# A change to a kernel

A Trainium2 kernel in raw Bass. Each change is traced through the code before it is run; then its result is given, and at the end why.

## The inputs

From the reference program:

~~~python
D_MODEL = 1024
BATCH = 1
SEQ = 1024
DEPTH = 2
DEC_BATCH = 8
DEC_SEQ = 8
PAST_LEN = 4096
PAGE_SIZE = 128
HEAD_DIM = 64
A_HEADS = 8
A_KV_HEADS = 2
A_GROUP = A_HEADS // A_KV_HEADS
A_WINDOW = 128
A_Q = A_HEADS * HEAD_DIM
A_KV = A_KV_HEADS * HEAD_DIM
B_WIDTH = D_MODEL // 2
CONV_WIDTH = 3
C_WIDTH = D_MODEL // 2
POOL_WINDOWS = (2, 4, 8, 16)
C_GROUPS = len(POOL_WINDOWS)
C_GROUP_WIDTH = C_WIDTH // C_GROUPS
POOL_MAX = max(POOL_WINDOWS)
D_HEADS = 8
D_QKV = D_HEADS * HEAD_DIM
D_BRANCHES = ((128, 1), (512, 4), (2048, 16))
D_WINDOW_MAX = max(w for w, _ in D_BRANCHES)
EVEN_IN = A_Q + 2 * A_KV + 3 * B_WIDTH
EVEN_MIX = A_Q + B_WIDTH
ODD_IN = C_WIDTH + 3 * D_QKV
ODD_MIX = C_WIDTH + D_QKV
D_MLP = 4 * D_MODEL
N_EVEN = (DEPTH + 1) // 2
N_ODD = DEPTH // 2
DEEPNORM_ALPHA = (2 * DEPTH) ** 0.25
DEEPNORM_BETA = (8 * DEPTH) ** -0.25
LN_EPS = 1e-5
kernel_name = "hybrid_swa_conv_pool_dilated_step"
~~~

The reference program's inputs, by name, type and shape:

~~~text
x_prompt: float32 [1, 1024, 1024]
x_sample: float32 [8, 8, 1024]
cache_a_k: float32 [1, 8, 128, 2, 64]
cache_a_v: float32 [1, 8, 128, 2, 64]
state_b_conv: float32 [1, 8, 2, 512]
state_c_pool: float32 [1, 8, 15, 512]
cache_d_k: float32 [1, 8, 2048, 8, 64]
cache_d_v: float32 [1, 8, 2048, 8, 64]
even_w_in: float32 [1, 1024, 2304]
even_b_in: float32 [1, 2304]
a_sinks: float32 [1, 8]
b_conv_w: float32 [1, 3, 512]
even_w_out: float32 [1, 1024, 1024]
even_b_out: float32 [1, 1024]
odd_w_in: float32 [1, 1024, 2048]
odd_b_in: float32 [1, 2048]
c_w_group: float32 [1, 4, 128, 128]
c_scale: float32 [1, 512]
odd_w_out: float32 [1, 1024, 1024]
odd_b_out: float32 [1, 1024]
mlp_w1: float32 [2, 1024, 4096]
mlp_w2: float32 [2, 4096, 1024]
ln1_g: float32 [2, 1024]
ln1_b: float32 [2, 1024]
ln2_g: float32 [2, 1024]
ln2_b: float32 [2, 1024]
~~~

## The kernel

This version passes the check below. Parts that the changes do not touch are left out, as marked.

~~~python
import numpy as np
import concourse.bass as bass
from concourse import mybir
from contextlib import ExitStack
P = 128
D_MODEL, SEQ, DEC_BATCH, DEC_SEQ = 1024, 1024, 8, 8
NS = DEC_BATCH * DEC_SEQ
NT = SEQ + NS
KC = D_MODEL // P
HD = 64
A_HEADS, A_WINDOW = 8, 128
B_WIDTH, CONV_W = 512, 3
D_HEADS = 8
D_BRANCHES = ((128, 1), (512, 4), (2048, 16))
D_WINDOW = 2048
POOL_WINDOWS = (2, 4, 8, 16)
POOL_HIST = 15
ALPHA = float(4 ** 0.25)
EPS = 1e-5
QSCALE = HD ** -0.5
NEG = -1.0e30
N_HB = 8
GROUP = ((0, 384), (384, 384), (768, 320))
TILE_COLS = P
N_TILES = 9
EVEN_IN, EVEN_OUT, MLP_TILES, ODD_IN, ODD_OUT = 18, 8, 64, 16, 8
T_EIN = 0
T_EOUT = T_EIN + EVEN_IN
T_MLP = (T_EOUT + EVEN_OUT, T_EOUT + EVEN_OUT + MLP_TILES + ODD_IN + ODD_OUT)
T_OIN = T_MLP[0] + MLP_TILES
T_OOUT = T_OIN + ODD_IN
W_TILES = T_MLP[1] + MLP_TILES
NSLOT = 4
NRAW = 2
C_EBIN = 0
C_CONV = C_EBIN + EVEN_IN
C_EBOUT = C_CONV + CONV_W * 4
C_OBIN = C_EBOUT + KC
C_CSCALE = C_OBIN + ODD_IN
C_OBOUT = C_CSCALE + 4
C_LNG = C_OBOUT + KC
C_LNB = C_LNG + 4 * KC
N_COLS = C_LNB + 4 * KC
U_EIN = 0
U_EOUT = U_EIN + 3 * EVEN_IN
U_MLP = (U_EOUT + 3 * EVEN_OUT, U_EOUT + 3 * EVEN_OUT + N_HB * 24 + 3 * ODD_IN + 12 + 3 * ODD_OUT)
U_OIN = U_MLP[0] + N_HB * 24
U_OOUT = U_OIN + 3 * ODD_IN + 12
H_UNITS = 12 * N_HB
BACK_CHUNKS = ((0, 1, 2), (3, 4, 5), (6, 7))
FRONT_AT = {8 * (g + 1) + 2 * tt: (g, tt) for g in range(3) for tt in range(3)}
SCALE_AT = {v + 2: gt for v, gt in FRONT_AT.items()}
BACK_AT = {8 * (g + 1) + 7 + p: (g, (2 * p, 2 * p + 1)) for g in range(3) for p in range(4)}
XS_IN, XS_MIX0, XS_LN0, XS_LN1, XS_MIX1, XS_LN2 = 0, 3, 6, 30, 54, 57
XS_LN = (XS_LN0, XS_LN1, XS_LN2)
NB_D = 10
KEYS_D = NB_D * P + NS
COPY_PARTS = 12
PAIRS_D = 4
STEPS_D = 8 * PAIRS_D
PER_SEQ = STEPS_D // DEC_BATCH
QB_ORDER = (7, 0, 6, 1, 5, 2, 4, 3)
N_JOBS_A = 17
def build(nc, io):
    F32, F32R = mybir.dt.float32, mybir.dt.float32r
    ALU, ACT, AX = mybir.AluOpType, mybir.ActivationFunctionType, mybir.AxisListType
    ctx = ExitStack()
    with ctx:
        place = [nc.sbuf_base + (-nc.sbuf_base) % 64]
        def at(name, shape, dtype, offset):
            return nc.alloc_sbuf_tensor_at(name, shape, dtype, offset=offset)
# ... lines 72 to 80 left out
        R = KC * NT * 4
        o_xr, o_hr, o_xs = room(R), room(R), room(2 * R)
        o_ws, o_wr, o_scr = room(NSLOT * 8192), room(NRAW * 4096), room(18432)
        X = at("X", [P, KC, NT], F32, o_xr)
        XS = at("XS", [P, 2, KC, NT], F32R, o_xs)
        HID = at("HID", [P, 2, 4, NT], F32R, o_hr)
        Y = at("Y", [P, KC, NT], F32, o_hr)
        WS = at("WS", [P, NSLOT, 2, 1024], F32R, o_ws)
        WR = at("WR", [P, NRAW, 1024], F32, o_wr)
        ZN = at("ZN", [P, 3, 1024], F32, o_scr)
        ZE = at("ZE", [P, 3, 1024], F32, o_hr)
        RT = at("RT", [P, 2, 384], F32, o_scr + 12288)
        ST = at("ST", [P, 2, 384], F32, o_scr + 15360)
        q = o_xr
        KCT = at("KCT", [P, DEC_BATCH, P], F32, q)
        VCA = at("VCA", [P, DEC_BATCH, P], F32, q + 4096)
        BAS = at("BAS", [P, 4, 192], F32, q + 8192)
        QS = at("QS", [P, DEC_BATCH, 4, DEC_SEQ], F32, q + 11264)
        VNA = at("VNA", [P, P], F32, q + 12288)
        KTA = at("KTA", [P, NT], F32, q + 3 * 4 * NT)
        VA = at("VA", [P, 8, P], F32, q + 4 * 4 * NT)
        CB = at("CB", [P, 2 + SEQ], F32, q + 21504)
        CV = at("CV", [P, NT], F32, q + 25632)
        HT = at("HT", [P, NT], F32, q + 29984)
        SMA = at("SMA", [P, 4, 256], F32, o_scr)
        PTA = at("PTA", [P, 8, P], F32, o_scr + 4096)
        BA = at("BA", [P, 2, 4, 256], F32, o_scr + 10240)
        VT0 = at("VT0", [P, 2, 384], F32, o_scr)
        KTD = at("KTD", [P, 4, NT], F32, o_xr)
        VD = at("VD", [P, 8, 512], F32, o_xr + R // 2)
        PA = at("PA", [P, 16 + SEQ], F32, o_scr)
        PB = at("PB", [P, 16 + SEQ], F32, o_scr + 4160)
        PO = at("PO", [P, NT], F32, o_scr + 8320)
        SA = at("SA", [P, DEC_BATCH, 23], F32, o_scr + 12672)
        SB = at("SB", [P, DEC_BATCH, 23], F32, o_scr + 13408)
        VT1 = at("VT1", [P, 2, 384], F32, o_scr + 14144)
        TH = at("TH", [P, 2, 2, SEQ], F32, o_ws)
        SMB = at("SMB", [P, 2, 2, SEQ], F32, o_xs)
        SML = at("SML", [P, 2, 2, SEQ // 2], F32, o_xs + 16384)
# ... lines 120 to 122 left out
        VCD = at("VCD", [P, NB_D, 512], F32, o_xs + 45056)
        PTL = at("PTL", [P, 8, P], F32, o_xs + 65536)
        PTB = at("PTB", [P, 16, P], F32, o_wr)
        SMS = at("SMS", [P, KEYS_D], F32, o_scr)
        PTS = at("PTS", [P, NB_D + 1, P], F32, o_scr + 5376)
        BS = at("BS", [P, KEYS_D], F32, o_scr + 11008)
        BNEW = at("BNEW", [P, DEC_BATCH, NS], F32, o_scr + 16384)
        QBD = at("QBD", [P, 2, 4, 32], F32, o_xr + 33792)
        IDN = small("IDN", [P, P])
        COLS = small("COLS", [P, N_COLS])
        SINK = small("SINK", [P, 12])
        RC = small("RC", [P, 4, 16])
        CS = small("CS", [P, 4, DEC_BATCH, 2 + DEC_SEQ])
        BCO = small("BCO", [P, 4, 2])
        KN = small("KN", [NS, 512])
        VN = small("VN", [NS, 512])
        US = small("US", [P, 4, DEC_BATCH, POOL_HIST + DEC_SEQ])
        UO = small("UO", [P, 4, POOL_HIST])
        BNS = small("BNS", [P, 12])
        MV = small("MV", [P, 2, 2])
        NM = small("NM", [P, 2])
        EPSC = small("EPSC", [P, 1])
        SD = small("SD", [P, 2])
        RS = small("RS", [P, 2])
        NW = small("NW", [P, 2])
        NSINK = small("NSINK", [P, 12])
        MXS = small("MXS", [P, 3])
        MNA = small("MNA", [P, 2, 2])
        MND = small("MND", [P, 4, 2])
        SMU = small("SMU", [P, 4, 2])
        RDD = small("RDD", [P, 4, 2])
        SUS = small("SUS", [P, 1])
        RDS = small("RDS", [P, 1])
        MNS = small("MNS", [P, 4])
        DS = small("DS", [P, 4])
        ES = small("ES", [P, 4])
        SUM = small("SUM", [P, 4])
        RD = small("RD", [P, 4])
        o_gw = room(2048)
        GW = at("GW", [P, 4, P], F32, o_gw)
        OS = small("OS", [P, P])
        assert place[0] <= nc.sbuf_top, (place[0], nc.sbuf_top)
        PS = ctx.enter_context(nc.psum_tensor("PS", [P, 8, 512], F32))
        def bank(b, n=512):
            return PS[:, b, 0:n]
        def sem(name):
            return ctx.enter_context(nc.semaphore(name))
# ... lines 170 to 178 left out
        p_mm, p_evac = sem("p_mm"), sem("p_evac")
        h_mm, h_evac, h_sq, hid_hi, hid_ready = sem("h_mm"), sem("h_evac"), sem("h_sq"), sem("hid_hi"), sem("hid_ready")
        x_hi, x_split, res_ready = sem("x_hi"), sem("x_split"), sem("res_ready")
        ft_mm, mv_ready, std_ready, rs_ready, zn_ready = (sem("ft_mm"), sem("mv_ready"), sem("std_ready"),
                                                          sem("rs_ready"), sem("zn_ready"))
        bt_mm, b_evac, b_hi, b_evac_odd = sem("bt_mm"), sem("b_evac"), sem("b_hi"), sem("b_evac_odd")
        dve_link, vt_mm, vt_evac = sem("dve_link"), sem("vt_mm"), sem("vt_evac")
# ... lines 186 to 196 left out
        copied, stored_a, stored_d, stored_y = sem("copied"), sem("stored_a"), sem("stored_d"), sem("stored_y")
        stored_s = sem("stored_s")
        def back_bank(l, g, k):
            return (2, 3, 6, 7)[k % 4] if (l, g) == (3, 2) else 2 + k % 2
        def rows_out(l, g):
            return ZE if (l, g) == (3, 2) else ZN
        def high_by_vector(l, g):
            return l % 2 == 0 and g > 0
        def rows_in(l, t):
            b = 0 if t % 2 else 6 if t >= 6 and l % 2 == 0 else 4
            return PS[:, b:b + 2, :].rearrange("p a b -> p (a b)")
        def col(i, n=P):
            return COLS[0:n, i:i + 1]
        def tile_rows(t):
            return NS if t == N_TILES - 1 else P
        def job_a(n):
            pair, qb = divmod(n, 8)
            if n == N_JOBS_A - 1:
                return 0, 0, 192, 2, 0
            return (pair, qb, P, 1, 0) if qb == 0 else (pair, qb, 2 * P, 2, (qb - 1) * P)
# ... lines 217 to 231 left out
        PIECES_S = (4, 4, 2)
        KCS = (KC0, KC1, KC2)
# ... lines 234 to 257 left out
        def _(sp):
            def weight(t, first=0):
                if t >= NRAW:
                    sp.wait_ge(w_split, t - NRAW + 1)
                sp.dma_start(WR[:, t % NRAW, :], io["w"][t, :, :]).then_inc(w_in[t % NRAW], 16)
            def weight_loop(i, t0, j):
                t = 8 * i + (t0 + j)
                sp.wait_ge(w_split, t - NRAW + 1)
                sp.dma_start(WR[:, (t0 + j) % NRAW, :],
                             io["w"][bass.ds(t, 1), :, :].rearrange("a p n -> (a p) n")).then_inc(w_in[(t0 + j) % NRAW], 16)
# ... lines 268 to 383 left out
            for g, (c0, gw) in enumerate(GROUP):
                sp.wait_ge(b_evac, 72 + 8 * (g + 1) - (4 if g == 2 else 0))
                if g == 2:
                    sp.wait_ge(b_evac_odd, 4)
                sp.dma_start(io["y"][:, :, c0:c0 + gw], X[:, :, c0:c0 + gw]).then_inc(stored_y, 16)
            sp.wait_ge(stored_y, 48)
            sp.wait_ge(stored_a, 16 * 23)
            sp.wait_ge(stored_s, 16 * 21)
            sp.wait_ge(copied, 16 * (2 + 2 * N_HB * COPY_PARTS))
        @block.gpsimd
        def _(pool):
            def rest(slot, raw, hi):
                pool.wait_ge(w_hi, hi)
                pool.tensor_tensor(WS[:, slot, 1, :], WR[:, raw, :], WS[:, slot, 0, :].bitcast(F32),
                                   ALU.subtract).then_inc(w_split, 1)
            def one(t):
                rest(t % NSLOT, t % NRAW, t + 1)
            def ln_low(l, phase, quarter):
                if quarter < 3:
                    g = phase - 2
                    c0, gw = GROUP[g]
                    for k in BACK_CHUNKS[quarter]:
                        pool.wait_ge(b_hi, 24 * l + 8 * g + k + 1)
                        pool.tensor_tensor(XS[:, 1, k, c0:c0 + gw], X[:, k, c0:c0 + gw],
                                           XS[:, 0, k, c0:c0 + gw].bitcast(F32), ALU.subtract).then_inc(x_split, 1)
            def between(l, t0):
                for j in range(4):
                    one(t0 + j)
                    ln_low(l, 2, j)
                for phase in (3, 4):
                    for j in range(4):
                        ln_low(l, phase, j)
            def mlp(l):
                t0 = T_MLP[l]
                between(2 * l, t0)
                with pool.Fori(0, N_HB - 1) as i:
                    for j in range(8):
                        t = t0 + 4 + j
                        rest(t % NSLOT, t % NRAW, 8 * i + (t + 1))
                for j in range(4):
                    one(t0 + 60 + j)
            for t in range(T_MLP[0]):
                one(t)
            mlp(0)
            between(1, T_OIN)
            for t in range(T_OIN + 4, T_MLP[1]):
                one(t)
            mlp(1)
        @block.scalar
        def _(act):
# ... lines 434 to 436 left out
            def split_high(stage, src):
                for g, (c0, gw) in enumerate(GROUP):
                    if stage == 0:
                        act.wait_ge(x_in[g], 16)
                    if stage == 1:
                        act.wait_ge(p_evac, U_EOUT - 6 + 2 * (g + 1))
                    for k in (0, KC // 2):
                        if stage == 0 and g == 0 and k:
                            act.wait_ge(x_in0b, 16)
                        act.activation(XS[:, 0, k:k + KC // 2, c0:c0 + gw], src[:, k:k + KC // 2, c0:c0 + gw],
                                       ACT.Copy).then_inc(x_hi, 1)
# ... lines 448 to 456 left out
            def ln_weave(l, v):
                if v in BACK_AT:
                    g, chunks = BACK_AT[v]
                    c0, gw = GROUP[g]
                    chunks = [k for k in chunks if (l, g) != (3, 2) or k % 2 == 0]
                    for k in chunks:
                        act.wait_ge(bt_mm, 24 * l + 8 * g + k + 1)
                        act.activation(X[:, k, c0:c0 + gw], bank(back_bank(l, g, k), gw), ACT.Identity,
                                       scale=col(C_LNG + KC * l + k), bias=col(C_LNB + KC * l + k)).then_inc(b_evac, 1)
                    for k in chunks:
                        if l < 3 and not high_by_vector(l, g):
                            act.wait_ge(b_evac, 24 * l + 8 * g + k + 1)
                            act.activation(XS[:, 0, k, c0:c0 + gw], X[:, k, c0:c0 + gw], ACT.Copy).then_inc(b_hi, 1)
                if v in SCALE_AT:
                    g, tt = SCALE_AT[v]
                    n = 9 * l + 3 * g + tt
                    r = tile_rows(3 * g + tt)
                    act.wait_ge(rs_ready, n + 1)
                    if n >= 3:
                        act.wait_ge(bt_mm, 24 * l + 8 * g - (8 if (l, g) == (3, 2) else 0))
                    act.activation(rows_out(l, g)[0:r, tt, :], rows_in(l, 3 * g + tt)[0:r, :], ACT.Identity,
                                   scale=RS[0:r, n % 2:n % 2 + 1], bias=NM[0:r, n % 2:n % 2 + 1]).then_inc(zn_ready, 1)
                if v in FRONT_AT:
                    g, tt = FRONT_AT[v]
                    n = 9 * l + 3 * g + tt
                    r = tile_rows(3 * g + tt)
                    act.wait_ge(mv_ready, n + 1)
                    act.activation(SD[0:r, n % 2:n % 2 + 1], MV[0:r, n % 2, 1:2], ACT.Sqrt,
                                   bias=EPSC[0:r, :]).then_inc(std_ready, 1)
            def v_evac(n, g, dst, last):
                act.wait_ge(vt_mm, n + 1)
                b = PS[:, 4 + n % 2, 0:384].rearrange("p (t f) -> p t f", t=3)
                if g < 2:
                    act.activation(dst, b, ACT.Copy).then_inc(vt_evac, 1)
                else:
                    act.activation(dst, b[:, 0:2, :], ACT.Copy)
                    act.activation(last, b[0:NS, 2, :], ACT.Copy).then_inc(vt_evac, 1)
# ... lines 494 to 540 left out
            def hidden_super(l, i, weave, copy):
                for g, (c0, gw) in enumerate(GROUP):
                    for j in range(4):
                        u = 4 * g + j
                        n = 12 * i + (H_UNITS * l + u)
                        if weave is not None and g < 2:
                            ln_weave(weave, 24 + 2 * u)
                        act.wait_ge(h_mm, n + 1)
                        act.activation(RT[:, u % 2, 0:gw], bank(4 + u % 2, gw), ACT.Relu).then_inc(h_evac, 1)
                        act.wait_ge(h_evac, n + 1)
                        if not (isinstance(n, int) and n < 2):
                            act.wait_ge(hid_ready, n - 1)
                        act.activation(ST[:, u % 2, 0:gw], RT[:, u % 2, 0:gw], ACT.Square).then_inc(h_sq, 1)
                        act.wait_ge(h_sq, n + 1)
                        act.activation(HID[:, 0, j, c0:c0 + gw], ST[:, u % 2, 0:gw], ACT.Copy).then_inc(hid_hi, 1)
                        cache_copy(*copy, u)
                        if weave is not None and g < 2:
                            ln_weave(weave, 24 + 2 * u + 1)
# ... lines 559 to 575 left out
            def mlp(l, name, out):
                residual(l, 0)
                residual(l, 1)
                for v in range(24):
                    ln_weave(2 * l, v)
                hidden_super(l, 0, 2 * l, (name, out, N_HB - 1))
                with act.Fori(0, N_HB - 1) as i:
                    hidden_super(l, i + 1, None, (name, out, i))
                for v in range(24):
                    ln_weave(2 * l + 1, v)
# ... lines 586 to 670 left out
            for v in range(24, 40):
                ln_weave(3, v)
        @block.vector
        def _(dve):
            links = [0]
            def link(ins):
                links[0] += 1
                ins.then_inc(dve_link, 1)
                dve.wait_ge(dve_link, links[0])
# ... lines 680 to 691 left out
            def w_high(t):
                dve.wait_ge(w_in[t % NRAW], 16 * (t // NRAW + 1))
                dve.tensor_copy(WS[:, t % NSLOT, 0, :], WR[:, t % NRAW, :]).then_inc(w_hi, 1)
# ... lines 695 to 697 left out
            def ln_weave(l, v):
                if v in BACK_AT and high_by_vector(l, BACK_AT[v][0]):
                    g, chunks = BACK_AT[v]
                    c0, gw = GROUP[g]
                    for k in chunks:
                        dve.wait_ge(b_evac, 24 * l + 8 * g + k + 1)
                        dve.tensor_copy(XS[:, 0, k, c0:c0 + gw], X[:, k, c0:c0 + gw]).then_inc(b_hi, 1)
                if v in FRONT_AT:
                    g, tt = FRONT_AT[v]
                    n = 9 * l + 3 * g + tt
                    r, e = tile_rows(3 * g + tt), slice(n % 2, n % 2 + 1)
                    FT = rows_in(l, 3 * g + tt)
                    if n >= 2:
                        dve.wait_ge(zn_ready, n - 1)
                    dve.wait_ge(ft_mm, n + 1)
                    dve.bn_stats(BNS[0:r, 0:6], FT[0:r, 0:512])
                    link(dve.bn_stats(BNS[0:r, 6:12], FT[0:r, 512:1024]))
                    dve.bn_aggr(MV[0:r, n % 2, :], BNS[0:r, :]).then_inc(mv_ready, 1)
                    dve.wait_ge(std_ready, n + 1)
                    link(dve.reciprocal(RS[0:r, e], SD[0:r, e]))
                    link(dve.scalar_tensor_tensor(out=NW[0:r, e], in0=MV[0:r, n % 2, 1:2], scalar=EPS, in1=RS[0:r, e],
                                                  op0=ALU.add, op1=ALU.mult))
                    link(dve.scalar_tensor_tensor(out=NW[0:r, e], in0=NW[0:r, e], scalar=-0.5, in1=RS[0:r, e],
                                                  op0=ALU.mult, op1=ALU.mult))
                    link(dve.scalar_tensor_tensor(out=RS[0:r, e], in0=NW[0:r, e], scalar=1.5, in1=RS[0:r, e],
                                                  op0=ALU.add, op1=ALU.mult))
                    dve.scalar_tensor_tensor(out=NM[0:r, e], in0=MV[0:r, n % 2, 0:1], scalar=-1.0, in1=RS[0:r, e],
                                             op0=ALU.mult, op1=ALU.mult).then_inc(rs_ready, 1)
            def taken(u):
                return bank(6 + u % 2)
            w_high(0)
# ... lines 729 to 880 left out
            def down_super(l, i, weave, first=False):
                for g, (c0, gw) in enumerate(GROUP):
                    for m in range(8):
                        v = 8 * g + m
                        dve.wait_ge(p_mm, 24 * i + (U_MLP[l] + v + 1))
                        if first:
                            dve.scalar_tensor_tensor(out=X[:, m, c0:c0 + gw], in0=X[:, m, c0:c0 + gw], scalar=ALPHA,
                                                     in1=taken(v)[:, 0:gw], op0=ALU.mult, op1=ALU.add).then_inc(p_evac, 1)
                        else:
                            dve.tensor_tensor(X[:, m, c0:c0 + gw], X[:, m, c0:c0 + gw], taken(v)[:, 0:gw],
                                              ALU.add).then_inc(p_evac, 1)
                        if g == 2 and m % 2 == 1:
                            if weave is None:
                                w_high_loop(i, T_MLP[l] + m // 2 + 2 * NSLOT)
                            elif l == 0:
                                w_high(T_OIN + m // 2)
                        if weave is not None:
                            ln_weave(weave, v)
            def mlp(l):
                hidden_low(l, 0, 2 * l)
                dve.wait_ge(x_split, XS_LN[2 * l] + 24)
                down_super(l, 0, None, True)
                hidden_low(l, 1, None)
                with dve.Fori(1, N_HB - 1) as i:
                    down_super(l, i, None)
                    hidden_low(l, i + 1, None)
                down_super(l, N_HB - 1, 2 * l + 1)
# ... lines 908 to 1056 left out
            for v in range(24, 40):
                ln_weave(3, v)
            c0, gw = GROUP[2]
            for k in range(1, KC, 2):
                dve.wait_ge(bt_mm, 88 + k + 1)
                dve.tensor_scalar(X[:, k, c0:c0 + gw], bank(back_bank(3, 2, k), gw), col(C_LNG + KC * 3 + k),
                                  col(C_LNB + KC * 3 + k), ALU.mult, ALU.add).then_inc(b_evac_odd, 1)
        @block.tensor
        def _(pe):
            def product(out, slot, off, nk, src, g, done, second=None, middle=None):
                c0, gw = GROUP[g]
                n = 0
                for k in range(nk):
                    if second is not None and k == nk // 2:
                        pe.wait_ge(second, 1)
                    if middle is not None and k == nk // 2:
                        middle()
                    for a, b in ((0, 0), (1, 0), (0, 1)):
                        last = pe.matmul(out[:, 0:gw], WS[:, slot, a, (off + k) * P:(off + k + 1) * P],
                                         src[:, b, k, c0:c0 + gw], start=(n == 0), stop=(n == 3 * nk - 1))
                        n += 1
                last.then_inc(done, 1)
            def unit(u, t, g, middle=None):
# ... lines 1080 to 1083 left out
                product(bank(6 + u % 2), t % NSLOT, 0, KC, XS, g, p_mm, None if u else x_split, middle)
            def ln_weave(l, v, group_done):
                if v in BACK_AT:
                    g, chunks = BACK_AT[v]
                    for k in chunks:
                        n = 24 * l + 8 * g + k
                        if k == 0:
                            pe.wait_ge(zn_ready, 9 * l + 3 * g + 3)
                        if (l, g) == (3, 2) and k >= 4:
                            pe.wait_ge(b_evac_odd if k % 2 else b_evac, (k - 3) // 2 if k % 2 else 88 + k // 2 - 1)
                        elif (l, g) == (3, 2):
                            pe.wait_ge(b_evac, 88)
                        elif n >= 2:
                            pe.wait_ge(b_evac, n - 1)
                        for tt in range(3):
                            r = tile_rows(3 * g + tt)
                            last = pe.transpose(PS[:, back_bank(l, g, k), tt * P:tt * P + r],
                                                rows_out(l, g)[0:r, tt, k * P:k * P + P],
                                                IDN[0:r, 0:r])
                        last.then_inc(bt_mm, 1)
                if v in FRONT_AT:
                    g, tt = FRONT_AT[v]
                    t = 3 * g + tt
                    r = tile_rows(t)
                    if tt == 0:
                        pe.wait_ge(p_evac, group_done[g])
                    if t >= 2:
                        pe.wait_ge(zn_ready, 9 * l + t - 1)
                    elif t == 0 and l % 2:
                        pe.wait_ge(h_evac, H_UNITS * (l + 1) // 2)
                    FT = rows_in(l, t)
                    for k in range(KC):
                        last = pe.transpose(FT[0:r, k * P:k * P + P], X[:, k, t * P:t * P + r], IDN[:, :])
                    last.then_inc(ft_mm, 1)
            def v_transpose(n, src, gw):
                if n >= 2:
                    pe.wait_ge(vt_evac, n - 1)
                for tt in range(3):
                    r = min(P, gw - tt * P)
                    last = pe.transpose(PS[0:r, 4 + n % 2, tt * P:tt * P + P], src[:, tt * P:tt * P + r], IDN[:, :])
                last.then_inc(vt_mm, 1)
# ... lines 1125 to 1237 left out
            def hidden_super(l, i, weave, done):
                t0 = T_MLP[l]
                for g in range(3):
                    if weave is not None:
                        pe.wait_ge(x_split, XS_LN[2 * l] + 8 * (g + 1))
                        if g == 0:
                            pe.wait_ge(zn_ready, 18 * l + 5)
                    for j in range(4):
                        u = 4 * g + j
                        n = 12 * i + (H_UNITS * l + u)
                        if g == 0:
                            pe.wait_ge(w_split, 8 * i + (t0 + j + 1))
                        if not (isinstance(n, int) and n < 2):
                            pe.wait_ge(h_evac, n - 1)
                        woven = weave is not None and g < 2
                        v = 24 + 2 * u
                        product(bank(4 + u % 2), (t0 + j) % NSLOT, 0, KC, XS, g, h_mm, None,
                                (lambda: ln_weave(weave, v, done)) if woven else None)
                        if woven:
                            ln_weave(weave, v + 1, done)
            def down_super(l, i, weave):
                t0 = T_MLP[l] + 4
                done = [U_MLP[l] + 24 * (N_HB - 1) + 8 * g + 8 for g in range(3)]
                for g in range(3):
                    pe.wait_ge(hid_ready, 12 * i + (H_UNITS * l + 4 * g + 4))
                    for j in range(4):
                        if g == 0:
                            pe.wait_ge(w_split, 8 * i + (t0 + j + 1))
                        for mm in range(2):
                            v = 8 * g + 2 * j + mm
                            pe.wait_ge(p_evac, 24 * i + (U_MLP[l] + v - 1))
                            product(bank(6 + v % 2), (t0 + j) % NSLOT, 4 * mm, 4, HID, g, p_mm)
                            if weave is not None:
                                ln_weave(weave, v, done)
                return done
            def mlp(l, done):
                hidden_super(l, 0, 2 * l, done)
                with pe.Fori(0, N_HB - 1) as i:
                    down_super(l, i, None)
                    hidden_super(l, i + 1, None, None)
                return down_super(l, N_HB - 1, 2 * l + 1)
# ... lines 1279 to 1422 left out
            for v in range(24, 40):
                ln_weave(3, v, done)
def slopes(n):
    return 2.0 ** (-8.0 * np.arange(1, n + 1) / n)
def dilated(dist):
    n = sum(((dist >= 0) & (dist <= w) & (dist % d == 0)).astype(np.float64) for w, d in D_BRANCHES)
    return np.where(n > 0, np.log(np.maximum(n, 1)), NEG)
# ... lines 1430 to 1439 left out
    for half in range(2):
# ... lines 1441 to 1467 left out
def kernel(x_prompt, x_sample, cache_a_k, cache_a_v, state_b_conv, state_c_pool, cache_d_k, cache_d_v,
# ... lines 1469 to 1473 left out
    A = np.asarray
    B = DEC_BATCH
# ... lines 1476 to 1482 left out
    def down_tiles(w):
        return A(w).reshape(4, P, 4, 2, P).transpose(2, 1, 3, 0, 4).reshape(4, P, 1024)
# ... lines 1485 to 1496 left out
    def columns(*vs):
        return [A(v).reshape(-1, P).T for v in vs]
    cols = np.concatenate(columns(A(even_b_in)[0][order], A(b_conv_w)[0], even_b_out, A(odd_b_in)[0][oorder], c_scale,
                                  odd_b_out, ln1_g[0], ln2_g[0], ln1_g[1], ln2_g[1],
                                  ln1_b[0], ln2_b[0], ln1_b[1], ln2_b[1]), 1)
# ... lines 1502 to 1514 left out
        gw=A(c_w_group)[0].transpose(1, 0, 2),
# ... lines 1516 to 1524 left out
    io = {k: nc.dram_tensor("in_" + k, v.shape, F32, kind="ExternalInput").ap() for k, v in ins.items()}
    io.update({k: nc.dram_tensor("out_" + k, v, F32, kind="ExternalOutput").ap() for k, v in outs.items()})
    io["spill"] = nc.dram_tensor("spill", (P, KC, NT), F32, kind="Internal").ap()
# ... lines 1528 to 1542 left out
~~~

## The check

Each version is built for the chip and then run in the instruction-level simulator with its race detector on. The run must end, and the outputs must be finite and agree with the reference within bounds. A version can fail by a data race, a semaphore race, a deadlock, NaN or inf, wrong values, a read of memory that it has not written, or a refusal by the build. The simulator fills memory that was never written with NaN and refuses most reads of bytes that still belong to an earlier tile.

## Change 1, to the kernel above

~~~diff
--- before.py
+++ after.py
@@ -23,6 +23,7 @@
 GROUP = ((0, 384), (384, 384), (768, 320))
 TILE_COLS = P
 N_TILES = 9
+LAST_C, LAST_D = (768, 192), (960, 128)
 EVEN_IN, EVEN_OUT, MLP_TILES, ODD_IN, ODD_OUT = 18, 8, 64, 16, 8
 T_EIN = 0
 T_EOUT = T_EIN + EVEN_IN
@@ -88,7 +89,7 @@
         WS = at("WS", [P, NSLOT, 2, 1024], F32R, o_ws)
         WR = at("WR", [P, NRAW, 1024], F32, o_wr)
         ZN = at("ZN", [P, 3, 1024], F32, o_scr)
-        ZE = at("ZE", [P, 3, 1024], F32, o_hr)
+        ZE = at("ZE", [P, N_TILES, 1024], F32, o_xs)
         RT = at("RT", [P, 2, 384], F32, o_scr + 12288)
         ST = at("ST", [P, 2, 384], F32, o_scr + 15360)
         q = o_xr
@@ -182,6 +183,7 @@
         ft_mm, mv_ready, std_ready, rs_ready, zn_ready = (sem("ft_mm"), sem("mv_ready"), sem("std_ready"),
                                                           sem("rs_ready"), sem("zn_ready"))
         bt_mm, b_evac, b_hi, b_evac_odd = sem("bt_mm"), sem("b_evac"), sem("b_hi"), sem("b_evac_odd")
+        d_half, zn_half = sem("d_half"), sem("zn_half")
         dve_link, vt_mm, vt_evac = sem("dve_link"), sem("vt_mm"), sem("vt_evac")
         kn_mm, kn_evac = sem("kn_mm"), sem("kn_evac")
         sa_mm, sa_min, sa_exp, sa_prob, pta_mm, pta_evac = (sem("sa_mm"), sem("sa_min"), sem("sa_exp"),
@@ -196,10 +198,10 @@
         bco_ready, uo_ready, po_ready = sem("bco_ready"), sem("uo_ready"), sem("po_ready")
         copied, stored_a, stored_d, stored_y = sem("copied"), sem("stored_a"), sem("stored_d"), sem("stored_y")
         stored_s = sem("stored_s")
-        def back_bank(l, g, k):
-            return (2, 3, 6, 7)[k % 4] if (l, g) == (3, 2) else 2 + k % 2
-        def rows_out(l, g):
-            return ZE if (l, g) == (3, 2) else ZN
+        def back_bank(k):
+            return 2 + k % 2
+        def rows_out(l, g, tt, r):
+            return ZE[0:r, 3 * g + tt, :] if l == 3 else ZN[0:r, tt, :]
         def high_by_vector(l, g):
             return l % 2 == 0 and g > 0
         def rows_in(l, t):
@@ -207,8 +209,10 @@
             return PS[:, b:b + 2, :].rearrange("p a b -> p (a b)")
         def col(i, n=P):
             return COLS[0:n, i:i + 1]
-        def tile_rows(t):
-            return NS if t == N_TILES - 1 else P
+        def tile_at(l, t):
+            if l == 3 and t >= 7:
+                return ((LAST_C[0] + P, LAST_C[1] - P), LAST_D)[t - 7]
+            return t * P, (NS if t == N_TILES - 1 else P)
         def job_a(n):
             pair, qb = divmod(n, 8)
             if n == N_JOBS_A - 1:
@@ -381,12 +385,14 @@
                     weight_loop(i, T_MLP[1] + 4, j)
             for t in range(W_TILES - 4, W_TILES):
                 weight(t)
-            for g, (c0, gw) in enumerate(GROUP):
-                sp.wait_ge(b_evac, 72 + 8 * (g + 1) - (4 if g == 2 else 0))
-                if g == 2:
-                    sp.wait_ge(b_evac_odd, 4)
+            for g, (c0, gw) in enumerate(GROUP[:2]):
+                sp.wait_ge(b_evac, 72 + 8 * (g + 1))
                 sp.dma_start(io["y"][:, :, c0:c0 + gw], X[:, :, c0:c0 + gw]).then_inc(stored_y, 16)
-            sp.wait_ge(stored_y, 48)
+            for (c0, gw), k0, nk, even, odd in ((LAST_C, 0, 8, 92, 4), (LAST_D, 0, 4, 96, 4), (LAST_D, 4, 4, 96, 8)):
+                sp.wait_ge(b_evac, even)
+                sp.wait_ge(b_evac_odd, odd)
+                sp.dma_start(io["y"][:, k0:k0 + nk, c0:c0 + gw], X[:, k0:k0 + nk, c0:c0 + gw]).then_inc(stored_y, 16)
+            sp.wait_ge(stored_y, 80)
             sp.wait_ge(stored_a, 16 * 23)
             sp.wait_ge(stored_s, 16 * 21)
             sp.wait_ge(copied, 16 * (2 + 2 * N_HB * COPY_PARTS))
@@ -454,35 +460,39 @@
             act.dma_start(GW[:, :, :], io["gw"][:, :, :]).then_inc(gw_in, 16)
             act.dma_start(io["a_ks"][:, 0:A_WINDOW - DEC_SEQ, :], io["cache_a_k"][:, DEC_SEQ:, :]).then_inc(copied, 16)
             act.dma_start(io["a_vs"][:, 0:A_WINDOW - DEC_SEQ, :], io["cache_a_v"][:, DEC_SEQ:, :]).then_inc(copied, 16)
+            def ln_affine(k, src, c0, gw, l):
+                return act.activation(X[:, k, c0:c0 + gw], src, ACT.Identity,
+                                      scale=col(C_LNG + KC * l + k), bias=col(C_LNB + KC * l + k))
+            def ln_back(l, g, chunks):
+                c0, gw = GROUP[g]
+                for k in chunks:
+                    act.wait_ge(bt_mm, 24 * l + 8 * g + k + 1)
+                    ln_affine(k, bank(back_bank(k), gw), c0, gw, l).then_inc(b_evac, 1)
+                for k in chunks:
+                    if l < 3 and not high_by_vector(l, g):
+                        act.wait_ge(b_evac, 24 * l + 8 * g + k + 1)
+                        act.activation(XS[:, 0, k, c0:c0 + gw], X[:, k, c0:c0 + gw], ACT.Copy).then_inc(b_hi, 1)
+            def ln_scale(l, g, tt):
+                n = 9 * l + 3 * g + tt
+                r = tile_at(l, 3 * g + tt)[1]
+                act.wait_ge(rs_ready, n + 1)
+                if n >= 3 and l < 3:
+                    act.wait_ge(bt_mm, 24 * l + 8 * g)
+                act.activation(rows_out(l, g, tt, r), rows_in(l, 3 * g + tt)[0:r, :], ACT.Identity,
+                               scale=RS[0:r, n % 2:n % 2 + 1], bias=NM[0:r, n % 2:n % 2 + 1]).then_inc(zn_ready, 1)
+            def ln_root(l, g, tt):
+                n = 9 * l + 3 * g + tt
+                r = tile_at(l, 3 * g + tt)[1]
+                act.wait_ge(mv_ready, n + 1)
+                act.activation(SD[0:r, n % 2:n % 2 + 1], MV[0:r, n % 2, 1:2], ACT.Sqrt,
+                               bias=EPSC[0:r, :]).then_inc(std_ready, 1)
             def ln_weave(l, v):
                 if v in BACK_AT:
-                    g, chunks = BACK_AT[v]
-                    c0, gw = GROUP[g]
-                    chunks = [k for k in chunks if (l, g) != (3, 2) or k % 2 == 0]
-                    for k in chunks:
-                        act.wait_ge(bt_mm, 24 * l + 8 * g + k + 1)
-                        act.activation(X[:, k, c0:c0 + gw], bank(back_bank(l, g, k), gw), ACT.Identity,
-                                       scale=col(C_LNG + KC * l + k), bias=col(C_LNB + KC * l + k)).then_inc(b_evac, 1)
-                    for k in chunks:
-                        if l < 3 and not high_by_vector(l, g):
-                            act.wait_ge(b_evac, 24 * l + 8 * g + k + 1)
-                            act.activation(XS[:, 0, k, c0:c0 + gw], X[:, k, c0:c0 + gw], ACT.Copy).then_inc(b_hi, 1)
+                    ln_back(l, *BACK_AT[v])
                 if v in SCALE_AT:
-                    g, tt = SCALE_AT[v]
-                    n = 9 * l + 3 * g + tt
-                    r = tile_rows(3 * g + tt)
-                    act.wait_ge(rs_ready, n + 1)
-                    if n >= 3:
-                        act.wait_ge(bt_mm, 24 * l + 8 * g - (8 if (l, g) == (3, 2) else 0))
-                    act.activation(rows_out(l, g)[0:r, tt, :], rows_in(l, 3 * g + tt)[0:r, :], ACT.Identity,
-                                   scale=RS[0:r, n % 2:n % 2 + 1], bias=NM[0:r, n % 2:n % 2 + 1]).then_inc(zn_ready, 1)
+                    ln_scale(l, *SCALE_AT[v])
                 if v in FRONT_AT:
-                    g, tt = FRONT_AT[v]
-                    n = 9 * l + 3 * g + tt
-                    r = tile_rows(3 * g + tt)
-                    act.wait_ge(mv_ready, n + 1)
-                    act.activation(SD[0:r, n % 2:n % 2 + 1], MV[0:r, n % 2, 1:2], ACT.Sqrt,
-                                   bias=EPSC[0:r, :]).then_inc(std_ready, 1)
+                    ln_root(l, *FRONT_AT[v])
             def v_evac(n, g, dst, last):
                 act.wait_ge(vt_mm, n + 1)
                 b = PS[:, 4 + n % 2, 0:384].rearrange("p (t f) -> p t f", t=3)
@@ -581,7 +591,7 @@
                 hidden_super(l, 0, 2 * l, (name, out, N_HB - 1))
                 with act.Fori(0, N_HB - 1) as i:
                     hidden_super(l, i + 1, None, (name, out, i))
-                for v in range(24):
+                for v in range(16 if l else 24):
                     ln_weave(2 * l + 1, v)
             mlp(0, "cache_d_k", "d_ks")
             for v in range(24, 40):
@@ -668,8 +678,35 @@
             act.wait_ge(pt_evac, len(turn))
             split_high(2, Y)
             mlp(1, "cache_d_v", "d_vs")
-            for v in range(24, 40):
-                ln_weave(3, v)
+            def last_c(k):
+                act.wait_ge(bt_mm, 88 + k + 1)
+                ln_affine(k, bank((2, 3, 0, 1)[k % 4], LAST_C[1]), *LAST_C, 3).then_inc(b_evac, 1)
+            ln_back(3, 0, (2, 3))
+            ln_root(3, 1, 0)
+            ln_back(3, 0, (4, 5))
+            ln_scale(3, 1, 0)
+            ln_back(3, 0, (6, 7))
+            for tt in (1, 2):
+                ln_root(3, 1, tt)
+                ln_scale(3, 1, tt)
+            ln_root(3, 2, 0)
+            ln_scale(3, 2, 0)
+            ln_back(3, 1, (0, 1))
+            ln_back(3, 1, (2, 3))
+            ln_root(3, 2, 1)
+            ln_scale(3, 2, 1)
+            ln_back(3, 1, (4, 5))
+            ln_back(3, 1, (6, 7))
+            last_c(0)
+            last_c(2)
+            ln_root(3, 2, 2)
+            last_c(4)
+            last_c(6)
+            act.wait_ge(rs_ready, 36)
+            act.activation(ZE[:, 8, 0:512], bank(6), ACT.Identity, scale=RS[:, 1:2], bias=NM[:, 1:2]).then_inc(zn_ready, 1)
+            act.wait_ge(bt_mm, 97)
+            for k in range(4):
+                ln_affine(k, PS[:, 4, k * P:k * P + P], *LAST_D, 3).then_inc(b_evac, 1)
         @block.vector
         def _(dve):
             links = [0]
@@ -703,26 +740,33 @@
                         dve.wait_ge(b_evac, 24 * l + 8 * g + k + 1)
                         dve.tensor_copy(XS[:, 0, k, c0:c0 + gw], X[:, k, c0:c0 + gw]).then_inc(b_hi, 1)
                 if v in FRONT_AT:
-                    g, tt = FRONT_AT[v]
-                    n = 9 * l + 3 * g + tt
-                    r, e = tile_rows(3 * g + tt), slice(n % 2, n % 2 + 1)
-                    FT = rows_in(l, 3 * g + tt)
-                    if n >= 2:
-                        dve.wait_ge(zn_ready, n - 1)
+                    ln_stats(l, *FRONT_AT[v])
+            def ln_stats(l, g, tt):
+                n = 9 * l + 3 * g + tt
+                r, e = tile_at(l, 3 * g + tt)[1], slice(n % 2, n % 2 + 1)
+                last = (l, g, tt) == (3, 2, 2)
+                FT = PS[:, 6:8, :].rearrange("p a b -> p (a b)") if last else rows_in(l, 3 * g + tt)
+                if n >= 2:
+                    dve.wait_ge(zn_ready, n - 1)
+                if last:
+                    dve.wait_ge(d_half, 1)
+                else:
                     dve.wait_ge(ft_mm, n + 1)
-                    dve.bn_stats(BNS[0:r, 0:6], FT[0:r, 0:512])
-                    link(dve.bn_stats(BNS[0:r, 6:12], FT[0:r, 512:1024]))
-                    dve.bn_aggr(MV[0:r, n % 2, :], BNS[0:r, :]).then_inc(mv_ready, 1)
-                    dve.wait_ge(std_ready, n + 1)
-                    link(dve.reciprocal(RS[0:r, e], SD[0:r, e]))
-                    link(dve.scalar_tensor_tensor(out=NW[0:r, e], in0=MV[0:r, n % 2, 1:2], scalar=EPS, in1=RS[0:r, e],
-                                                  op0=ALU.add, op1=ALU.mult))
-                    link(dve.scalar_tensor_tensor(out=NW[0:r, e], in0=NW[0:r, e], scalar=-0.5, in1=RS[0:r, e],
-                                                  op0=ALU.mult, op1=ALU.mult))
-                    link(dve.scalar_tensor_tensor(out=RS[0:r, e], in0=NW[0:r, e], scalar=1.5, in1=RS[0:r, e],
-                                                  op0=ALU.add, op1=ALU.mult))
-                    dve.scalar_tensor_tensor(out=NM[0:r, e], in0=MV[0:r, n % 2, 0:1], scalar=-1.0, in1=RS[0:r, e],
-                                             op0=ALU.mult, op1=ALU.mult).then_inc(rs_ready, 1)
+                dve.bn_stats(BNS[0:r, 0:6], FT[0:r, 0:512])
+                if last:
+                    dve.wait_ge(ft_mm, n + 1)
+                link(dve.bn_stats(BNS[0:r, 6:12], FT[0:r, 512:1024]))
+                dve.bn_aggr(MV[0:r, n % 2, :], BNS[0:r, :]).then_inc(mv_ready, 1)
+                dve.wait_ge(std_ready, n + 1)
+                link(dve.reciprocal(RS[0:r, e], SD[0:r, e]))
+                link(dve.scalar_tensor_tensor(out=NW[0:r, e], in0=MV[0:r, n % 2, 1:2], scalar=EPS, in1=RS[0:r, e],
+                                              op0=ALU.add, op1=ALU.mult))
+                link(dve.scalar_tensor_tensor(out=NW[0:r, e], in0=NW[0:r, e], scalar=-0.5, in1=RS[0:r, e],
+                                              op0=ALU.mult, op1=ALU.mult))
+                link(dve.scalar_tensor_tensor(out=RS[0:r, e], in0=NW[0:r, e], scalar=1.5, in1=RS[0:r, e],
+                                              op0=ALU.add, op1=ALU.mult))
+                dve.scalar_tensor_tensor(out=NM[0:r, e], in0=MV[0:r, n % 2, 0:1], scalar=-1.0, in1=RS[0:r, e],
+                                         op0=ALU.mult, op1=ALU.mult).then_inc(rs_ready, 1)
             def taken(u):
                 return bank(6 + u % 2)
             w_high(0)
@@ -879,7 +923,7 @@
                         if weave is not None and g < 2:
                             ln_weave(weave, 24 + 2 * u + 1)
             def down_super(l, i, weave, first=False):
-                for g, (c0, gw) in enumerate(GROUP):
+                for g, (c0, gw) in enumerate(GROUP[:2] if weave == 3 else GROUP):
                     for m in range(8):
                         v = 8 * g + m
                         dve.wait_ge(p_mm, 24 * i + (U_MLP[l] + v + 1))
@@ -1054,17 +1098,38 @@
             for s in range(2):
                 out_super(1, s)
             mlp(1)
-            for v in range(24, 40):
-                ln_weave(3, v)
-            c0, gw = GROUP[2]
+            def last_sum(m):
+                c0, gw = LAST_C
+                dve.wait_ge(p_mm, U_MLP[1] + 24 * (N_HB - 1) + 16 + m + 1)
+                dve.tensor_tensor(X[:, m, c0:c0 + gw], X[:, m, c0:c0 + gw], taken(m)[:, 0:gw], ALU.add).then_inc(p_evac, 1)
+            def ln_affine(k, src, c0, gw):
+                dve.tensor_scalar(X[:, k, c0:c0 + gw], src, col(C_LNG + KC * 3 + k), col(C_LNB + KC * 3 + k),
+                                  ALU.mult, ALU.add).then_inc(b_evac_odd, 1)
+            last_sum(0)
+            ln_stats(3, 1, 0)
+            last_sum(1)
+            last_sum(2)
+            ln_stats(3, 1, 1)
+            for m in (3, 4, 5):
+                last_sum(m)
+            ln_stats(3, 1, 2)
+            for m in (6, 7):
+                last_sum(m)
+            for tt in range(3):
+                ln_stats(3, 2, tt)
+            dve.wait_ge(rs_ready, 36)
+            dve.tensor_scalar(ZE[:, 8, 512:1024], bank(7), MV[:, 1, 0:1], RS[:, 1:2], ALU.subtract, ALU.mult)\
+               .then_inc(zn_half, 1)
             for k in range(1, KC, 2):
                 dve.wait_ge(bt_mm, 88 + k + 1)
-                dve.tensor_scalar(X[:, k, c0:c0 + gw], bank(back_bank(3, 2, k), gw), col(C_LNG + KC * 3 + k),
-                                  col(C_LNB + KC * 3 + k), ALU.mult, ALU.add).then_inc(b_evac_odd, 1)
+                ln_affine(k, bank((2, 3, 0, 1)[k % 4], LAST_C[1]), *LAST_C)
+            dve.wait_ge(bt_mm, 98)
+            for k in range(4):
+                ln_affine(4 + k, PS[:, 5, k * P:k * P + P], *LAST_D)
         @block.tensor
         def _(pe):
-            def product(out, slot, off, nk, src, g, done, second=None, middle=None):
-                c0, gw = GROUP[g]
+            def product(out, slot, off, nk, src, cols, done, second=None, middle=None):
+                c0, gw = cols
                 n = 0
                 for k in range(nk):
                     if second is not None and k == nk // 2:
@@ -1081,40 +1146,37 @@
                     pe.wait_ge(w_split, t + 1)
                 if u >= 2:
                     pe.wait_ge(p_evac, u - 1)
-                product(bank(6 + u % 2), t % NSLOT, 0, KC, XS, g, p_mm, None if u else x_split, middle)
+                product(bank(6 + u % 2), t % NSLOT, 0, KC, XS, GROUP[g], p_mm, None if u else x_split, middle)
+            def ln_back(l, g, chunks):
+                for k in chunks:
+                    n = 24 * l + 8 * g + k
+                    if k == 0:
+                        pe.wait_ge(zn_ready, 9 * l + 3 * g + 3)
+                    if n >= 2:
+                        pe.wait_ge(b_evac, n - 1)
+                    for tt in range(3):
+                        r = tile_at(l, 3 * g + tt)[1]
+                        last = pe.transpose(PS[:, back_bank(k), tt * P:tt * P + r],
+                                            rows_out(l, g, tt, r)[:, k * P:k * P + P], IDN[0:r, 0:r])
+                    last.then_inc(bt_mm, 1)
+            def ln_front(l, g, tt, group_done):
+                t = 3 * g + tt
+                x0, r = tile_at(l, t)
+                if tt == 0:
+                    pe.wait_ge(p_evac, group_done[g])
+                if t >= 2:
+                    pe.wait_ge(zn_ready, 9 * l + t - 1)
+                elif t == 0 and l % 2:
+                    pe.wait_ge(h_evac, H_UNITS * (l + 1) // 2)
+                FT = rows_in(l, t)
+                for k in range(KC):
+                    last = pe.transpose(FT[0:r, k * P:k * P + P], X[:, k, x0:x0 + r], IDN[:, :])
+                last.then_inc(ft_mm, 1)
             def ln_weave(l, v, group_done):
                 if v in BACK_AT:
-                    g, chunks = BACK_AT[v]
-                    for k in chunks:
-                        n = 24 * l + 8 * g + k
-                        if k == 0:
-                            pe.wait_ge(zn_ready, 9 * l + 3 * g + 3)
-                        if (l, g) == (3, 2) and k >= 4:
-                            pe.wait_ge(b_evac_odd if k % 2 else b_evac, (k - 3) // 2 if k % 2 else 88 + k // 2 - 1)
-                        elif (l, g) == (3, 2):
-                            pe.wait_ge(b_evac, 88)
-                        elif n >= 2:
-                            pe.wait_ge(b_evac, n - 1)
-                        for tt in range(3):
-                            r = tile_rows(3 * g + tt)
-                            last = pe.transpose(PS[:, back_bank(l, g, k), tt * P:tt * P + r],
-                                                rows_out(l, g)[0:r, tt, k * P:k * P + P],
-                                                IDN[0:r, 0:r])
-                        last.then_inc(bt_mm, 1)
+                    ln_back(l, *BACK_AT[v])
                 if v in FRONT_AT:
-                    g, tt = FRONT_AT[v]
-                    t = 3 * g + tt
-                    r = tile_rows(t)
-                    if tt == 0:
-                        pe.wait_ge(p_evac, group_done[g])
-                    if t >= 2:
-                        pe.wait_ge(zn_ready, 9 * l + t - 1)
-                    elif t == 0 and l % 2:
-                        pe.wait_ge(h_evac, H_UNITS * (l + 1) // 2)
-                    FT = rows_in(l, t)
-                    for k in range(KC):
-                        last = pe.transpose(FT[0:r, k * P:k * P + P], X[:, k, t * P:t * P + r], IDN[:, :])
-                    last.then_inc(ft_mm, 1)
+                    ln_front(l, *FRONT_AT[v], group_done)
             def v_transpose(n, src, gw):
                 if n >= 2:
                     pe.wait_ge(vt_evac, n - 1)
@@ -1251,14 +1313,14 @@
                             pe.wait_ge(h_evac, n - 1)
                         woven = weave is not None and g < 2
                         v = 24 + 2 * u
-                        product(bank(4 + u % 2), (t0 + j) % NSLOT, 0, KC, XS, g, h_mm, None,
+                        product(bank(4 + u % 2), (t0 + j) % NSLOT, 0, KC, XS, GROUP[g], h_mm, None,
                                 (lambda: ln_weave(weave, v, done)) if woven else None)
                         if woven:
                             ln_weave(weave, v + 1, done)
             def down_super(l, i, weave):
                 t0 = T_MLP[l] + 4
                 done = [U_MLP[l] + 24 * (N_HB - 1) + 8 * g + 8 for g in range(3)]
-                for g in range(3):
+                for g in range(2 if weave == 3 else 3):
                     pe.wait_ge(hid_ready, 12 * i + (H_UNITS * l + 4 * g + 4))
                     for j in range(4):
                         if g == 0:
@@ -1266,7 +1328,7 @@
                         for mm in range(2):
                             v = 8 * g + 2 * j + mm
                             pe.wait_ge(p_evac, 24 * i + (U_MLP[l] + v - 1))
-                            product(bank(6 + v % 2), (t0 + j) % NSLOT, 4 * mm, 4, HID, g, p_mm)
+                            product(bank(6 + v % 2), (t0 + j) % NSLOT, 4 * mm, 4, HID, GROUP[g], p_mm)
                             if weave is not None:
                                 ln_weave(weave, v, done)
                 return done
@@ -1420,8 +1482,67 @@
             pe.wait_ge(od_evac, STEPS_D)
             pe.wait_ge(pt_evac, len(turn))
             done = mlp(1, out_projection(1, T_OOUT, U_OOUT, XS_MIX1))
-            for v in range(24, 40):
-                ln_weave(3, v, done)
+            t0, u0 = T_MLP[1] + 4 * (2 * N_HB - 1), U_MLP[1] + 24 * (N_HB - 1)
+            def last_unit(m):
+                pe.wait_ge(p_evac, u0 + 16 + m - 1)
+                product(bank(6 + m % 2), (t0 + m // 2) % NSLOT, 4 * (m % 2), 4, HID, LAST_C, p_mm)
+            def last_rows(j):
+                c0, r = LAST_D
+                b, half = 6 + j // 2, j % 2
+                if half == 0:
+                    pe.wait_ge(p_evac, u0 + 23 + j // 2)
+                    for i in range(4):
+                        pe.matmul(PS[:, b, i * P:i * P + P], X[:, 2 * j + i, c0:c0 + r], IDN[:, :],
+                                  start=(i == 0), stop=False)
+                for k in range(4):
+                    for x, w in ((0, 0), (0, 1), (1, 0)):
+                        last = pe.matmul(PS[:, b, 256 * half:256 * half + 256], HID[:, x, k, c0:c0 + r],
+                                         WS[:, (t0 + j) % NSLOT, w, :].rearrange("p (m k f) -> p m k f", m=2, k=4)[:, :, k, :],
+                                         start=False, stop=(half == 1 and k == 3 and (x, w) == (1, 0)))
+                if half:
+                    last.then_inc(ft_mm if j == 3 else d_half, 1)
+            pe.wait_ge(hid_ready, H_UNITS * 2)
+            last_unit(0)
+            ln_back(3, 0, (2, 3))
+            ln_front(3, 1, 0, done)
+            last_unit(1)
+            ln_back(3, 0, (4, 5))
+            last_unit(2)
+            ln_back(3, 0, (6, 7))
+            ln_front(3, 1, 1, done)
+            for m in (3, 4, 5):
+                last_unit(m)
+            ln_front(3, 1, 2, done)
+            last_unit(6)
+            last_unit(7)
+            ln_front(3, 2, 0, done)
+            last_rows(0)
+            ln_back(3, 1, (0, 1))
+            ln_back(3, 1, (2, 3))
+            ln_front(3, 2, 1, done)
+            last_rows(1)
+            ln_back(3, 1, (4, 5))
+            ln_back(3, 1, (6, 7))
+            last_rows(2)
+            last_rows(3)
+            pe.wait_ge(zn_ready, 35)
+            for k in range(KC):
+                if k < 2:
+                    pe.wait_ge(b_evac, 88)
+                if k >= 4:
+                    pe.wait_ge(b_evac_odd if k % 2 else b_evac, (k - 3) // 2 if k % 2 else 88 + k // 2 - 1)
+                for x0, tt, r in ((0, 0, P), (P, 1, LAST_C[1] - P)):
+                    last = pe.transpose(PS[:, (2, 3, 0, 1)[k % 4], x0:x0 + r], ZE[0:r, 6 + tt, k * P:k * P + P], IDN[0:r, 0:r])
+                last.then_inc(bt_mm, 1)
+            for half in range(2):
+                if half:
+                    pe.wait_ge(zn_half, 1)
+                else:
+                    pe.wait_ge(zn_ready, 36)
+                for i in range(4):
+                    last = pe.transpose(PS[:, 4 + half, i * P:i * P + P],
+                                        ZE[:, 8, (4 * half + i) * P:(4 * half + i + 1) * P], IDN[:, :])
+                last.then_inc(bt_mm, 1)
 def slopes(n):
     return 2.0 ** (-8.0 * np.arange(1, n + 1) / n)
 def dilated(dist):
~~~

### Trace

1. Hunks in order.
- New constants `LAST_C` (768,192) and `LAST_D` (960,128).
- `ZE` grows to 9 tiles and moves from `o_hr` to `o_xs`.
- Semaphores `d_half` and `zn_half` are new.
- `back_bank`, `rows_out` and `tile_at` change; for l=3 tile 7 is (896,64) and tile 8 is (960,128).
- SP stores y in five DMAs and waits for 80.
- ACT's weave is split into `ln_back`, `ln_scale` and `ln_root`. For l=1 its mlp stops at v=15, and a hand-ordered tail follows.
- DVE gains `ln_stats`, `last_sum`, a half normalisation of `ZE[:, 8]`, and a tail. Its last `down_super` covers two groups.
- PE: `product` takes columns; `last_unit` and `last_rows` are new, with a hand-ordered tail on banks 0-7.

2. Does `ZE` overwrite live `XS`? It takes 9*4096 = 36864 bytes at `o_xs`. `XS[:,0]` is 34816 bytes, so 2048 bytes of `XS[:,1]` are covered too. The last XS readers are PE's hidden products of super 7. The first ZE write is `ln_scale(3,0,0)`, behind `rs_ready` 28, itself behind `ft_mm` 28, incremented by a PE transpose issued after those products. The Trainium skill, "TensorE: Matmul & The Clock Gate", states that matmuls complete in program order. The XS writers precede those products through `x_split`. Nothing collides, and the growth stays inside the 2R region.

3. The dropped ZN reuse wait (`n >= 3 and l < 3`): for l=3 each tile has its own row `3*g+tt`, so no slot is reused.

4. Split at v=16. FRONT for g=0 is at 8, 10, 12; SCALE at 10, 12, 14; BACK (0,1) at 15. All engines cover these within v<16. The tails start with back chunks (2,3) and g=1 statistics, so nothing is doubled or missed. DVE's dropped g=2 in the weave has no `w_high` for l=1.

5. Does the interleaving deadlock? Let u0 be the base of the last super.
- PE `last_unit(0)` waits `p_evac` u0+15, then back (2,3) waits `b_evac` 73 and 74, and front(1,0) waits u0+16 and `zn_ready` 29. All come from earlier work or ACT's preceding back steps.
- DVE does `last_sum(0)` and stats(1,0); ACT's root and scale follow back (2,3). ACT's back (4,5) lies between root and scale. PE reaches that back after `last_unit(1)`, which needs only u0+16.
- `last_unit(2)` needs u0+17, which is `last_sum(0)`. Back (6,7) needs `b_evac` 77 and 78, from ACT's (4,5).
- Front(1,1) needs `zn_ready` 30. Units 3, 4, 5 need u0+18, 19, 20: sums 1, 2, 3. Sum 3 follows stats(1,1), whose root follows ACT's back (6,7), already issued by PE.
- Front(1,2) needs `zn_ready` 31; units 6 and 7 need sums 4 and 5, both before stats(1,2). Front(2,0) needs u0+24 and `zn_ready` 32. DVE supplies sums 6 and 7 after stats(1,2).
No cycle so far.

6. Middle of the tail. `last_rows(0)` waits u0+23, the evacuation of m=6 from bank 6. Back(1,(0,1)) needs `zn_ready` 33 and `b_evac` 79, 80. Back (2,3) needs 81, 82, from ACT after scale(2,0). Front(2,1) uses banks 0-1 and waits `zn_ready` 33, which frees tile 5. Back (4,5) needs 83 and 84 (ACT back (2,3), before root(2,1)). Back (6,7) needs 85 and 86 (ACT's (4,5), after scale(2,1), whose front PE has issued). This proceeds.

7. Are the `last_rows` sums right? The down tile order is j, p, mm, k, f, matching `"p (m k f) -> p m k f"`; fixing k leaves 2x128 columns, namely model columns 256j to 256j+255. Bank `6+j//2` at `256*half` agrees. HID as stationary gives [128 rows, 256]. The pairs (0,0),(0,1),(1,0) are the same three terms `product` uses. X chunks `2*j+i` for j=0 and 2 give 0-3 and 4-7; multiplying by `IDN` transposes X without loss of layout.

8. Does `start=(i == 0)` damage the bank? The PSUM page says it clears the whole bank's bits on written quadrants, and a later matmul overwrites where clear. So i=1,2,3 overwrite their own columns, and all weight products then add. No second start lands in bank 6 or 7 before they are read. `stop` is set only on the last matmul of the second half, and the same page gives that flag no effect on hardware.

9. Is X at 960:1088 complete and unaltered? Supers 0 to 6 add all 320 columns on DVE. The last super's `last_sum` touches 768:960 only, so the residual is not added twice. The `p_evac` waits order the earlier adds, and ACT and DVE rewrite these columns only after `bt_mm` 97 and 98.

10. Tile 8 statistics. `d_half` is incremented after j=1, so bank 6 is complete; PE then writes bank 7 while DVE reads bank 6. DVE waits `ft_mm` 36 before bank 7; counts run 28 to 35 for tiles 0-7, and 36 is j=3. Slot 1 of MV, RS and NM was last used by n=33, freed by `zn_ready` 34. The final link and `rs_ready` 36 order RS and NM for ACT and DVE. ACT computes x*RS+NM; DVE computes (x-mean)*RS: equal. They read different banks, 6 and 7.

11. Last back banks. k=0,1 use 2,3 behind `b_evac` 88; k=2,3 use 0,1 behind `zn_ready` 35, freeing tile 7. k=4 and 6 wait 89 and 90, `last_c(0)` and `last_c(2)`. k=5 and 7 wait `b_evac_odd` 1 and 2, for k=1 and 3. Cycle? DVE's odd copies need root(2,2) on ACT, after `last_c(0)` and `last_c(2)`, which need only `bt_mm` 89 and 91. PE's k=0..3 need no odd count. ACT's `last_c(6)` needs PE k=5, hence odd 1, which no longer depends on ACT once root is done. It drains.

12. Final halves. Bank 4 is free since `zn_ready` 34; half 0 waits `zn_ready` 36 and half 1 `zn_half` 1. ACT reads bank 4 after `bt_mm` 97, DVE bank 5 after 98, while PE writes only the other. ZE rows are full: tile 7 has 64 rows written and `IDN[0:r, 0:r]` matches.

13. Stores. Group 0 and 1 wait 80 and 88. LAST_C waits 92 and odd 4; LAST_D k<4 waits 96, k>=4 odd 8. The counts match 4+4 and 4+4 increments, each semaphore having one writer. Five DMAs give 80.

14. The bodies of `group_product`, `out_projection` and the like are left out; whether one still passes `g` to `product` is not visible. The pointer scalars are all [P,1] fp32, and no new GpSimd access touches PSUM.

15. Weighing: no printed line gives a fault. The riskiest new access is the accumulation of tile 8 in banks 6-7, closed by `pe.wait_ge(p_evac, u0 + 23 + j // 2)` and the `d_half`/`ft_mm` waits. The move of ZE over XS is closed by `ft_mm`. The forecast is that it passes, with some doubt left over unseen lines.

Verdict before the run: it passes the check (chance of passing: 86 in 100).

### Result

The version passed the check. It also gave the right result on a Trainium2 chip.

## Why change 1 passed

A near version failed with a data race:

~~~text
PsumBankConflict: PSUM bank conflict (core 0): Activation READ(PS) and the earlier DVE READ(PS) both use PSUM bank 4, partitions 0-31, and nothing orders them: the earlier instruction is DVE instruction #2028 and engine Activation is only synchronized with DVE instructions through #2024.
[cut]
~~~

From that version to this one:

~~~diff
--- before.py
+++ after.py
@@ -389,5 +389,5 @@
                 sp.wait_ge(b_evac, 72 + 8 * (g + 1))
                 sp.dma_start(io["y"][:, :, c0:c0 + gw], X[:, :, c0:c0 + gw]).then_inc(stored_y, 16)
-            for (c0, gw), k0, nk, even, odd in ((LAST_C, 0, 8, 92, 4), (LAST_D, 0, 4, 94, 6), (LAST_D, 4, 4, 96, 8)):
+            for (c0, gw), k0, nk, even, odd in ((LAST_C, 0, 8, 92, 4), (LAST_D, 0, 4, 96, 4), (LAST_D, 4, 4, 96, 8)):
                 sp.wait_ge(b_evac, even)
                 sp.wait_ge(b_evac_odd, odd)
@@ -705,7 +705,7 @@
             act.wait_ge(rs_ready, 36)
             act.activation(ZE[:, 8, 0:512], bank(6), ACT.Identity, scale=RS[:, 1:2], bias=NM[:, 1:2]).then_inc(zn_ready, 1)
-            for k in range(0, KC, 2):
-                act.wait_ge(bt_mm, 96 + k // 4 + 1)
-                ln_affine(k, PS[:, 4 + k // 4, k % 4 * P:k % 4 * P + P], *LAST_D, 3).then_inc(b_evac, 1)
+            act.wait_ge(bt_mm, 97)
+            for k in range(4):
+                ln_affine(k, PS[:, 4, k * P:k * P + P], *LAST_D, 3).then_inc(b_evac, 1)
         @block.vector
         def _(dve):
@@ -1124,7 +1124,7 @@
                 dve.wait_ge(bt_mm, 88 + k + 1)
                 ln_affine(k, bank((2, 3, 0, 1)[k % 4], LAST_C[1]), *LAST_C)
-            for k in range(1, KC, 2):
-                dve.wait_ge(bt_mm, 96 + k // 4 + 1)
-                ln_affine(k, PS[:, 4 + k // 4, k % 4 * P:k % 4 * P + P], *LAST_D)
+            dve.wait_ge(bt_mm, 98)
+            for k in range(4):
+                ln_affine(4 + k, PS[:, 5, k * P:k * P + P], *LAST_D)
         @block.tensor
         def _(pe):
~~~

The place closest to breaking is the final read-out of the last tile. PE puts four transposes of `ZE[:, 8]` in bank 4 and four in bank 5. The engines are then split by bank. ACT waits `bt_mm` 97 and reads `PS[:, 4, ...]` for k 0 to 3; DVE waits `bt_mm` 98 and reads `PS[:, 5, ...]` for chunks 4 to 7. While ACT reads bank 4, PE may write only bank 5.

The near version split by parity. After `bt_mm` 97, ACT took k=0,2 and DVE took k=1,3, all from bank 4, with no wait between the two engines. The message reports an Activation read and an earlier DVE read of bank 4, partitions 0-31, that nothing orders. It does not name the lines, but the version that passed differs only in how these reads, and the matching ones of bank 5, are divided and in the SP counts that follow.

The message shows the deciding rule for two reads of one bank and quadrant; the PSUM skill page states that such reads conflict at disjoint columns too. The SP counts follow the new split: chunks 0 to 3 are complete at `b_evac` 96, and chunks 4 to 7 at `b_evac_odd` 8.

Tile 8's statistics keep the same separation: DVE reads bank 6 after `d_half` while PE fills bank 7. Then ACT scales bank 6 and DVE bank 7.

The trace in hindsight. The forecast was right. Step 12 decided it: "ACT reads bank 4 after `bt_mm` 97, DVE bank 5 after 98". It did not state the read-against-read rule, though step 10 separated banks 6 and 7 the same way. Step 13's counts for the stores hold. Step 14 rested on left-out lines that might call `product`; the pass settles that doubt for this build.

To carry over. When a PSUM read-out is shared between ScalarE and VectorE, list which bank each engine reads after each wait, and check that they never hold the same bank and quadrant unordered, even for reads of disjoint columns; when the split moves, recount the semaphores that gate the stores.
